# A change to a kernel

A Trainium2 kernel in raw Bass for eight cores. Each change is traced through the code before it is run; then its result is given, and at the end why.

## The inputs

From the reference program:

~~~python
D_MODEL = 1024
BATCH = 16
SEQ = 256
DEPTH = 1
DEC_BATCH = 4
DEC_SEQ = 4096
PAST_LEN = 512
GRID_W = 64
N_ATT_HEADS = 8
DIFF_HEAD_DIM = 64
V_HEAD_DIM = 2 * DIFF_HEAD_DIM
QK_WIDTH = N_ATT_HEADS * 2 * DIFF_HEAD_DIM
D_ATT = N_ATT_HEADS * V_HEAD_DIM
D_LRU = 1024
N_LRU_BLOCKS = 8
LRU_BLOCK = D_LRU // N_LRU_BLOCKS
CONV_WIDTH = 4
LRU_C = 8.0
D_MIX = D_ATT + D_LRU
SPLITS = (QK_WIDTH, 2 * QK_WIDTH, 2 * QK_WIDTH + D_ATT, 2 * QK_WIDTH + 2 * D_ATT, 2 * QK_WIDTH + 2 * D_ATT + D_LRU)
D_IN_TOTAL = 2 * QK_WIDTH + 2 * D_ATT + 2 * D_LRU
ROPE_BASE = 10000.0
Q_BLOCK = 128
EPS = 1e-6
def setup_inputs(seed: int = 0) -> dict:
    key = jax.random.key(seed)
    ks = jax.random.split(key, 32)
    f32 = jnp.float32
    nrm = lambda k, s, sc: jax.random.normal(k, s, f32) * sc
    a0 = jax.random.uniform(ks[20], (DEPTH, 2, D_LRU), f32, 0.9, 0.999)
    s0 = a0 ** (1.0 / LRU_C)
    return {
        "x_prompt": nrm(ks[0], (BATCH, SEQ, D_MODEL), 1.0),
        "x_sample": nrm(ks[1], (DEC_BATCH, DEC_SEQ, D_MODEL), 1.0),
        "cache_k": nrm(ks[2], (DEC_BATCH, DEPTH, PAST_LEN, N_ATT_HEADS, 2 * DIFF_HEAD_DIM), 1.0),
        "cache_v": nrm(ks[3], (DEC_BATCH, DEPTH, PAST_LEN, N_ATT_HEADS, V_HEAD_DIM), 1.0),
        "state_lru": nrm(ks[4], (DEC_BATCH, DEPTH, 2, D_LRU), 0.5),
        "c": nrm(ks[5], (DEC_BATCH, D_MODEL), 1.0),
        "c_ctx": nrm(ks[6], (D_MODEL,), 1.0),
        "w_ada": nrm(ks[7], (DEPTH, D_MODEL, 3 * D_MODEL), 0.5 * D_MODEL ** -0.5),
        "b_ada": nrm(ks[8], (DEPTH, 3 * D_MODEL), 0.02),
        "g_pre": 1.0 + nrm(ks[9], (DEPTH, D_MODEL), 0.02),
        "w_in": nrm(ks[10], (DEPTH, D_MODEL, D_IN_TOTAL), D_MODEL ** -0.5),
        "lambda_q1": nrm(ks[11], (DEPTH, DIFF_HEAD_DIM), 0.1),
        "lambda_k1": nrm(ks[12], (DEPTH, DIFF_HEAD_DIM), 0.1),
        "lambda_q2": nrm(ks[13], (DEPTH, DIFF_HEAD_DIM), 0.1),
        "lambda_k2": nrm(ks[14], (DEPTH, DIFF_HEAD_DIM), 0.1),
        "g_subln": 1.0 + nrm(ks[15], (DEPTH, V_HEAD_DIM), 0.02),
        "conv_w": nrm(ks[16], (DEPTH, CONV_WIDTH, D_LRU), CONV_WIDTH ** -0.5),
        "conv_b": nrm(ks[17], (DEPTH, D_LRU), 0.02),
        "w_rgate": nrm(ks[18], (DEPTH, 2, N_LRU_BLOCKS, LRU_BLOCK, LRU_BLOCK), LRU_BLOCK ** -0.5),
        "b_rgate": nrm(ks[19], (DEPTH, 2, D_LRU), 0.02),
        "w_igate": nrm(ks[21], (DEPTH, 2, N_LRU_BLOCKS, LRU_BLOCK, LRU_BLOCK), LRU_BLOCK ** -0.5),
        "b_igate": nrm(ks[22], (DEPTH, 2, D_LRU), 0.02),
        "lru_lambda": jnp.log(s0) - jnp.log1p(-s0),
        "w_out": nrm(ks[23], (DEPTH, D_MIX, D_MODEL), D_MIX ** -0.5),
        "g_post": 1.0 + nrm(ks[24], (DEPTH, D_MODEL), 0.02),
    }
~~~

## The kernel

This version passes the check below. Parts that the changes do not touch are left out, as marked.

~~~python
import contextlib
import numpy as np
import concourse.bass as bass
import concourse.mybir as mybir
from concourse.bass_utils import run_bass_kernel_spmd
F32 = mybir.dt.float32
BF16 = mybir.dt.bfloat16
AF = mybir.ActivationFunctionType
ALU = mybir.AluOpType
AX = mybir.AxisListType
NCORES = 8
T_S = 4096
# ... lines 13 to 18 stand in the diff
NJ = 8
NU = 146
NJOB = 10
# ... lines 22 to 38 left out
COST = {"K": 1.75, "Q": 1.75, "X": 1.75, "LG": 1.75, "PK": 1.75, "PQ": 1.75, "V": 1.85, "G": 1.85, "PT": 1.8, "C": 1.1,
# ... lines 40 to 44 left out
LRU_AT = [("X", 7, 0), ("X", 6, 3), ("C", 7, 6), ("X", 5, 8), ("C", 6, 11), ("R", 0, 12), ("I", 0, 13), ("X", 4, 15), ("C", 5, 17),
          ("R", 1, 18), ("I", 1, 19), ("R", 2, 21), ("I", 2, 22), ("X", 3, 24), ("C", 4, 27), ("X", 2, 30), ("C", 3, 33),
          ("R", 3, 38), ("I", 3, 39), ("R", 4, 41), ("I", 4, 42), ("X", 1, 44), ("C", 2, 47), ("R", 5, 49), ("I", 5, 50),
          ("X", 0, 52), ("C", 1, 55), ("C", 0, 58), ("R", 6, 64), ("I", 6, 65), ("R", 7, 67), ("I", 7, 68), ("R", 8, 70), ("I", 8, 71),
          ("X", 8, 74), ("LG", 0, 79), ("R", 9, 85), ("I", 9, 86), ("R", 10, 88), ("I", 10, 89), ("R", 11, 91), ("I", 11, 92),
          ("C", 8, 94), ("LG", 1, 98), ("R", 12, 106), ("I", 12, 107), ("R", 13, 109), ("I", 13, 110), ("LG", 2, 103),
          ("LG", 3, 114), ("LG", 4, 122)]
def plan_fill():
# ... lines 53 to 75 left out
    for i in range(20):
        for hc in range(2):
            at = 38 + 3.375 * (2 * i + hc) if i < 16 else NU + 8 + i
            want.append((LAST + at, len(want), "O", i, hc))
# ... lines 80 to 104 left out
def plan_steps():
# ... lines 106 to 117 left out
    for k, (kind, h, n) in enumerate(FILL):
# ... lines 119 to 172 left out
        if kind == "X" and n == 8 and h + 1 < NJ:
            put("POOL", s + 1, "load_wx", h + 1, 0)
        if kind == "LG" and n == 4 and h + 1 < NJ:
            put("POOL", s + 1, "load_wl", h + 1, 0)
        if kind == "I" and n == 13 and h + 1 < NJ:
            put("POOL", s + 1, "load_wt", h + 1, 0)
        if kind == "G" and n == 4 and h + 1 < NH:
            put("POOL", s + 1, "load_wg", h + 1, 0)
        if kind == "CK" and h + 1 < NH:
            put("POOL", s + 1, "load_ck", h + 1, 0)
    for h in range(NH):
        for b in range(5):
            e = pair_end(h, b) + (5 if b == 0 else 1)
            put("DVE", e + 1, "squares", h, b)
            put("POOL", e + 1, "rstd", h, b)
            put("DVE", e + 4, "apply", h, b)
    for h in range(1, NH):
        done = max(slot_of(*f) for f in FILL if f[1] == h - 1 and f[0] in ("Q", "K", "V", "PK", "PQ", "PT"))
        put("POOL", done + 1, "load_wq", h, 0)
        put("POOL", NU * (h - 1) + 131, "load_cv", h, 0)
# ... lines 193 to 197 left out
assert min(slot_of("G", NH - 1, b) for b in range(5)) > WO_SLOT
def bcast_last(ap2, n):
    return bass.AP(ap2.tensor, ap2.offset, list(ap2.ap) + [[0, n]])
# ... lines 201 to 203 left out
def build_program():
    nc = bass.Bass("TRN2", target_bir_lowering=False)
    def din(name, shape, dt=F32):
        return nc.dram_tensor(name, list(shape), dt, kind="ExternalInput").ap()
    def dout(name, shape):
        return nc.dram_tensor(name, list(shape), F32, kind="ExternalOutput").ap()
    xs = din("xs", [T_S, 1024])
    xp = din("xp", [T_P, 1024])
    ck = din("ck", [512, 1024])
# ... lines 213 to 222 stand in the diff
    rope_d = din("rope", [8, 128, 2, 512])
    w_x = din("w_x", [8, 1024, 128])
    w_gl = din("w_gl", [8, 1024, 128])
    w_gate = din("w_gate", [128, 8 * 4 * 128])
    lru_vec = din("lru_vec", [128, 8 * 14])
    w_out = din("w_out", [2048, 1024])
    lam_v = din("lam_v", [128, 256])
    gsub_r = din("gsub_r", [128, 128])
# ... lines 231 to 237 left out
    place = [(nc.sbuf_base + 31) // 32 * 32]
    def sb(name, free, dt):
        n = int(np.prod(free))
        nb = (n * (4 if dt == F32 else 2) + 31) // 32 * 32
        assert place[0] + nb <= nc.sbuf_usable_end, (name, place[0], nb)
        ap = nc.alloc_sbuf_tensor_at(name, [128, n], dt, offset=place[0]).ap()
        place[0] += nb
        if len(free) == 2:
            ap = ap.rearrange("p (a b) -> p a b", a=free[0])
        elif len(free) == 3:
            ap = ap.rearrange("p (a b c) -> p a b c", a=free[0], b=free[1])
        return ap
    ident = sb("ident", [128], BF16)
    pmat = sb("pmat_t", [128], BF16)
    modAB = sb("modAB", [16, 2], F32)
    nlam = sb("nlam", [2], F32)
    gs = sb("gs", [128], F32)
    lvec = sb("lvec", [8, 14], F32)
    lcon = sb("lcon", [8, 8], F32)
    st_out = sb("st_out", [8, 4], F32)
    small = sb("small", [64], F32)
    zero_c = sb("zero_c", [1], F32)
    nhalf = sb("nhalf", [4], F32)
    ht_place = place[0]
    hT = sb("hT", [8, T_S + T_P], BF16)
    after_hT = place[0]
    wq = sb("wq", [8, 384], BF16)
    wga = sb("wga", [8, 128], BF16)
    wx = sb("wx", [8, 128], BF16)
    wgl = sb("wgl", [8, 128], BF16)
# ... lines 268 to 275 stand in the diff
    vp = sb("vp", [4, 130], BF16)
    shared = place[0]
    gatt = [sb("gatt%d" % i, [4, 128], F32) for i in range(2)]
# ... lines 279 to 293 left out
    lru_place = place[0]
# ... lines 295 to 303 left out
    sg = sb("sg", [512], F32)
    lru_b = sb("lru_b", [512], BF16)
    after_lru = place[0]
# ... lines 307 to 326 stand in the diff
    mix7 = [sb("mix7_%d" % i, [512], BF16) for i in range(2)]
    junk = sb("junk", [512], BF16)
    ss_e = sb("ss_e", [20, 2], F32)
    vr_e = sb("vr_e", [20], F32)
    rs_e = sb("rs_e", [20], F32)
    assert place[0] <= after_lru
    place[0] = ht_place
# ... lines 334 to 337 left out
    assert place[0] <= after_hT
# ... lines 339 to 341 left out
    def bank(i):
        return PS[:, i, :] if i < 4 else (PV[:, i - 4, :] if i < 6 else PF[:, i - 6, :])
    def bank_bf(i):
        return bank(i).bitcast(BF16)
# ... lines 346 to 365 left out
    wqkv_v = [w_qkv[h].rearrange("(kc p) n -> p kc n", p=128) for h in range(NH)]
    wga_v = [w_ga[h].rearrange("(kc p) n -> p kc n", p=128) for h in range(NH)]
    wada_v = w_ada.rearrange("(kc p) n -> p kc n", p=128)
    wx_v = [w_x[j].rearrange("(kc p) n -> p kc n", p=128) for j in range(NJ)]
    wgl_v = [w_gl[j].rearrange("(kc p) n -> p kc n", p=128) for j in range(NJ)]
# ... lines 371 to 376 left out
    with contextlib.ExitStack() as st:
        def sem(name):
            return st.enter_context(nc.semaphore(name))
# ... lines 380 to 400 stand in the diff
        s_a_hT = sem("a_hT")
        s_pe_fill = sem("pe_fill")
        s_evac = [sem("evac%d" % i) for i in range(2)]
# ... lines 404 to 411 left out
        s_p_ones = sem("p_ones")
# ... lines 413 to 462 left out
        def gate_of(h, b):
            return gat7[b] if h == NH - 1 else gatt[(5 * h + b) % 2]
        def read_out(e, kind, h, n):
# ... lines 466 to 480 stand in the diff
                    read_out(e, SWAP[kind], h, n)
# ... lines 482 to 488 stand in the diff
            def mix_store(h, b):
                t0 = T_OWN if b == 0 else (b - 1) * 512
                read_out(e, "MT", h, b)
# ... lines 492 to 551 left out
        def pool_program(e):
            e.memset(ident, 0.0).then_inc(s_p_ident, 1)
            e.wait_ge(s_p_ident, 1)
            e.affine_select(out=ident, in_=ident, pattern=[[-1, 128]], compare_op=ALU.not_equal, fill=1.0, base=0,
                            channel_multiplier=1).then_inc(s_p_ident, 1)
            e.memset(zero_c, 0.0).then_inc(s_p_ones, 1)
            e.memset(nhalf, -0.5).then_inc(s_p_ones, 1)
            e.memset(vh[:, :, 128:130], 1.0).then_inc(s_p_ones, 1)
            e.memset(vp[:, :, 128:130], 1.0).then_inc(s_p_ones, 1)
            def load_wq(h):
                if h > 0:
                    e.wait_ge(s_pe_fill, max(FIDX[f] for f in FILL if f[1] == h - 1 and f[0] in ("Q", "K", "V", "PK", "PQ", "PT")) + 1)
                e.dma_start(out=wq, in_=wqkv_v[h], max_dma_last_dim=4096).then_inc(s_d_wq, 16)
            def load_wga(h):
                if h > 0:
                    written(e, "G", h - 1, 4)
                e.dma_start(out=wga, in_=wga_v[h], max_dma_last_dim=4096).then_inc(s_d_wga, 16)
            def load_wx(j):
                if j > 0:
                    written(e, "X", j - 1, 8)
                e.dma_start(out=wx, in_=wx_v[j], max_dma_last_dim=4096).then_inc(s_d_wx, 16)
            def load_wgl(j):
                if j > 0:
                    written(e, "LG", j - 1, 4)
                e.dma_start(out=wgl, in_=wgl_v[j], max_dma_last_dim=4096).then_inc(s_d_wgl, 16)
            def load_wt(j):
                if j > 0:
                    written(e, "I", j - 1, 13)
                e.dma_start(out=wt.rearrange("p a b -> p (a b)"), in_=w_gate[:, j * 512:(j + 1) * 512], max_dma_last_dim=4096).then_inc(s_d_wt, 16)
            def load_ck(h):
                if h > 0:
                    written(e, "CK", h - 1, 0)
                e.dma_start(out=ckb, in_=ck_v[:, :, h * 128:(h + 1) * 128], max_dma_last_dim=4096).then_inc(s_d_ck, 16)
            def load_cv(h):
# ... lines 586 to 604 stand in the diff
                r = RIDX[SWAP[kind], h, g]
                read_out(e, kind, h, g)
                if h > 0:
# ... lines 608 to 612 left out
                e.tensor_tensor(dst, rt1, rt2, ALU.add).then_inc(s_p_rope, 1)
            def gate_scale(h, b):
# ... lines 615 to 617 left out
                e.tensor_tensor(ga, ga, bcast_mid(gs, 4), ALU.mult).then_inc(s_p_gg, 1)
            def sub_rstd(h, b):
# ... lines 620 to 623 left out
                e.tensor_scalar(vr_j, ss_j, 1.0 / 128, EPS, ALU.mult, ALU.add).then_inc(s_p_vr, 1)
# ... lines 625 to 627 left out
                e.tensor_tensor(rs_j, vr_j, nhalf, ALU.pow).then_inc(s_p_rs, 1)
# ... lines 629 to 637 left out
            def gate_square(j, s):
# ... lines 639 to 642 left out
                e.tensor_tensor(Mset[k % NSET], Aset[k % NSET], Aset[k % NSET], ALU.mult).then_inc(s_p_M, 1)
            def load_wO():
                e.wait_ge(s_v_lo, 5 * NJ)
                e.wait_ge(s_d_lo, 16 * 5 * NJ)
                for c4 in range(4):
                    e.dma_start(out=wO[:, c4 * 4:(c4 + 1) * 4, :], in_=wout_v[:, c4 * 4:(c4 + 1) * 4, :],
                                max_dma_last_dim=4096).then_inc(s_d_wO, 16)
            def out_rstd(i):
                e.wait_ge(s_a_so, 2 * i + 2)
                e.tensor_tensor(vr_e[:, i:i + 1], ss_e[:, i, 0:1], ss_e[:, i, 1:2], ALU.add).then_inc(s_p_ve, 1)
                e.wait_ge(s_p_ve, 2 * i + 1)
                e.tensor_scalar(vr_e[:, i:i + 1], vr_e[:, i:i + 1], 1.0 / 1024, EPS, ALU.mult, ALU.add).then_inc(s_p_ve, 1)
                e.wait_ge(s_p_ve, 2 * i + 2)
                e.tensor_tensor(rs_e[:, i:i + 1], vr_e[:, i:i + 1], nhalf[:, 0:1], ALU.pow).then_inc(s_p_ro, 1)
            def out_add(i):
                e.wait_ge(s_v_yt, i + 1)
                e.wait_ge(s_d_xr[i % 4], 16 * (i // 4 + 1))
                e.tensor_tensor(yt[i % 4], yt[i % 4], xr[i % 4], ALU.add).then_inc(s_p_yt, 1)
            def add_states(j, n):
                c = G_ORDER[n]
                if c == 8:
                    e.wait_ge(s_v_st, 4 * (j + 1))
                    e.tensor_tensor(hf[0], hf[0], hf[1], ALU.add).then_inc(s_p_hs, 1)
# ... lines 666 to 672 stand in the diff
                        rope_add(n[0], h, n[1])
                    elif step == "ub":
                        chunk_bf16(h, n)
# ... lines 676 to 681 left out
                    elif step == "rstd":
                        sub_rstd(h, n)
                    elif step == "load_wq":
                        load_wq(h)
                    elif step == "load_wg":
                        load_wga(h)
                    elif step == "load_wx":
                        load_wx(h)
                    elif step == "load_wl":
                        load_wgl(h)
                    elif step == "load_wt":
                        load_wt(h)
                    elif step == "load_ck":
                        load_ck(h)
                    elif step == "load_cv":
                        load_cv(h)
# ... lines 698 to 700 left out
                        out_rstd(h)
                    elif step == "out_add":
                        out_add(h)
# ... lines 704 to 748 stand in the diff
                p, job, t, nt = unit(u)
                if U >= 2:
                    e.wait_ge(s_a_E, U - 1)
# ... lines 752 to 760 left out
                for kk in range(2):
                    for m in range(2):
                        x = mm(bank(2 * (U % 2) + m)[:, kk * 256:(kk + 1) * 256], kt_ap(job, 2 * t + kk)[m * 64:(m + 1) * 64, :],
                               q_ap(job)[m * 64:(m + 1) * 64, :], True, True)
                x.then_inc(s_pe_S, 1)
            def values(U):
# ... lines 767 to 769 left out
                if U == 0:
                    e.wait_ge(s_p_ones, 4)
# ... lines 772 to 779 left out
                for kk in range(2):
                    for m in range(2):
                        for qs in range(2):
                            x = mm(region(2 * m + qs), Et[U % 3][:, m, kk * 256 + qs * 128:kk * 256 + (qs + 1) * 128], v_ap(job, 2 * t + kk),
# ... lines 784 to 788 left out
            def project(k, w, c):
                for kc in range(8):
                    x = mm(fbank(k), w[:, kc, :], hT[:, kc, hcols(c)], kc == 0, kc == 7)
                x.then_inc(s_pe_fill, 1)
            def project_tiles(k, w, cols, n):
                for ii, c in enumerate(cols):
                    for kc in range(8):
                        x = mm(fbank(k)[:, ii * n:(ii + 1) * n], hT[:, kc, c], w[:, kc, :], kc == 0 and ii == 0, kc == 7, True)
                x.then_inc(s_pe_fill, 1)
            def rope_swap(k, kind, h, g):
                read_out(e, SWAP[kind], h, g)
                mm(fbank(k), pmat, qb, True, True).then_inc(s_pe_fill, 1)
            def cache_k(k, h):
                e.wait_ge(s_d_ck, 16 * (h + 1))
                for t in range(4):
                    x = e.transpose(out=fbank(k).bitcast(BF16)[:, t * 128:(t + 1) * 128], in_=ckb[:, t, :], identity=ident)
                x.then_inc(s_pe_fill, 1)
            def mix_transposes(k, h, b):
                e.wait_ge(s_v_att, 5 * h + b + 1)
                for ii in range(4):
                    x = e.transpose(out=fbank(k).bitcast(BF16)[:, ii * 128:(ii + 1) * 128], in_=att_b[:, ii, :], identity=ident)
# ... lines 810 to 822 left out
            def lru_gate(k, j, s, which):
                c, d = DC[s]
                e.wait_ge(s_p_ub, 9 * j + C_ORDER.index(c) + 1)
                mm(fbank(k), wt[:, 2 * d + which, :], ub[uslot(c)], True, True).then_inc(s_pe_fill, 1)
            def project_out(k, i, hc):
# ... lines 828 to 831 left out
                for c in range(15):
                    mm(fbank(k), mt[b % 2][:, c, cols], wO[:, c if c < 7 else c + 1, hc * 512:(hc + 1) * 512], c == 0, False)
                read_out(e, "MT", NH - 1, b)
                mm(fbank(k), mix7[b % 2][:, cols], wO[:, 7, hc * 512:(hc + 1) * 512], False, True).then_inc(s_pe_fill, 1)
            def fill(k):
# ... lines 837 to 856 left out
                elif kind == "X":
# ... lines 858 to 871 left out
            e.wait_ge(s_d_pmat, 16)
# ... lines 873 to 878 left out
                while k < NF and FILL_SLOT[k] == U:
                    fill(k)
                    k += 1
# ... lines 882 to 902 stand in the diff
                e.wait_ge(s_v_mod, 3)
                e.wait_ge(s_pe_tr, 4 * g + 4)
                for kc in (2, 3):
                    x = act(hT[:, kc, g * 512:(g + 1) * 512], bank_bf(pb + 1)[:, (kc % 2) * 512:(kc % 2) * 512 + 512], AF.Identity,
                            modAB[:, 8 + kc, j:j + 1], modAB[:, kc, j:j + 1])
                x.then_inc(s_a_hT, 1)
# ... lines 909 to 915 stand in the diff
                if U >= 3:
                    e.wait_ge(s_pe_AV, U - 2)
                b = 2 * (U % 2)
                act(Et[U % 3].rearrange("p a b -> p (a b)"), PS[:, b:b + 2, :].rearrange("p a b -> p (a b)"), AF.Exp, 0.125).then_inc(s_a_E, 1)
# ... lines 920 to 927 left out
            def lru_r(j, s):
# ... lines 929 to 934 left out
                act(Aset[k % NSET], fbank(f), AF.Tanh, 0.5, lcon[:, j, d:d + 1]).then_inc(s_evac[f % 2], 1)
            def lru_i(j, s):
# ... lines 937 to 940 left out
                act(Iset[k % NSET], fbank(f), AF.Tanh, 0.5, lcon[:, j, 2 + d:3 + d]).then_inc(s_evac[f % 2], 1)
                read_out(e, "R", j, s)
                act(Aset[k % NSET], Aset[k % NSET], AF.Exp, lcon[:, j, 4 + d:5 + d], lcon[:, j, 4 + d:5 + d]).then_inc(s_a_ex, 1)
            def roots(j, q):
                for s in BATCHES[q]:
                    k = NDC * j + s
                    e.wait_ge(s_p_M, k + 1)
                    act(Mset[k % NSET], Mset[k % NSET], AF.Sqrt, -1.0, 1.0).then_inc(s_a_sq, 1)
# ... lines 949 to 952 left out
            def out_squares(i, hc):
                written(e, "O", i, hc)
                if 2 * i + hc > 0:
                    e.wait_ge(s_a_so, 2 * i + hc)
                e.activation(out=junk, in_=fbank(FIDX["O", i, hc]), func=AF.Square, scale=1.0, bias=0.0,
                             accum_out=ss_e[:, i, hc:hc + 1]).then_inc(s_a_so, 1)
# ... lines 959 to 973 left out
                        out_squares(h, n)
        def vector_program(e):
            e.wait_ge(s_a_cs, 1)
# ... lines 977 to 1001 stand in the diff
                e.wait_ge(s_pe_tr, 4 * g + 4)
                for kc in (0, 1, 4, 5, 6, 7):
# ... lines 1004 to 1028 stand in the diff
                written(e, kind, h, g)
                if r > 0:
                    pk, ph, pg = ROPES[r - 1]
# ... lines 1032 to 1035 left out
                e.tensor_tensor(rt1, fbank(k), tab[r % 2][:, 0, :], ALU.mult).then_inc(s_evac[k % 2], 1)
            def rope_second(kind, h, g):
                k, r = FIDX[kind, h, g], RIDX[SWAP[kind], h, g]
                written(e, kind, h, g)
                e.tensor_tensor(rt2, fbank(k), tab[r % 2][:, 1, :], ALU.mult).then_inc(s_evac[k % 2], 1)
# ... lines 1041 to 1070 left out
            def gate(h, b):
# ... lines 1072 to 1075 left out
                e.scalar_tensor_tensor(ga, ga, 1.0, fbank(k), ALU.add, ALU.mult).then_inc(s_evac[k % 2], 1)
# ... lines 1077 to 1082 left out
            def finish_job(h, p):
# ... lines 1084 to 1091 left out
                e.reciprocal(rden, a_[:, :, 128]).then_inc(s_v_rd, 1)
                e.wait_ge(s_v_rd, n + 1)
                e.tensor_scalar(rden[:, 2:4], rden[:, 2:4], nlam[:, 0:1], None, ALU.mult).then_inc(s_v_rd2, 1)
                for qs in range(2):
                    e.tensor_scalar(a_[:, qs, 0:128], a_[:, qs, 0:128], rden[:, qs:qs + 1], None, ALU.mult).then_inc(s_v_o1, 1)
                e.wait_ge(s_v_rd2, n + 1)
                for qs in range(2):
                    e.wait_ge(s_v_o1, 2 * n + qs + 1)
                    e.scalar_tensor_tensor(o_j[:, 2 * (p % 2) + qs, :], a_[:, 2 + qs, 0:128], rden[:, 2 + qs:3 + qs], a_[:, qs, 0:128],
                                           ALU.mult, ALU.add).then_inc(s_v_o, 1)
            def sub_squares(h, b):
# ... lines 1103 to 1106 left out
                e.tensor_tensor(osq, o_j, o_j, ALU.mult).then_inc(s_v_osq, 1)
# ... lines 1108 to 1110 left out
                e.tensor_reduce(ss_j, osq, AX.X, ALU.add).then_inc(s_v_ss, 1)
# ... lines 1112 to 1147 left out
            def take_conv(j, c):
# ... lines 1149 to 1156 left out
                e.tensor_scalar(uf[uslot(c)], fbank(k), lvec[:, j, 5:6], None, ALU.add).then_inc(s_evac[k % 2], 1)
            def gated_input(j, s):
# ... lines 1159 to 1161 left out
                e.scalar_tensor_tensor(Iset[k % NSET], Iset[k % NSET], 1.0, uf[uslot(c)], ALU.add, ALU.mult).then_inc(s_v_iu, 1)
            def scan(j, s):
# ... lines 1164 to 1168 left out
                e.tensor_tensor(I_, I_, Mset[k % NSET], ALU.mult).then_inc(s_v_im, 1)
# ... lines 1170 to 1183 left out
                elif d == 0:
# ... lines 1185 to 1187 left out
                    e.tensor_tensor_scan(hf[c % 2], A_, I_, init, ALU.mult, ALU.add).then_inc(s_v_sc, 1)
                else:
                    init = lcon[:, j, 7:8] if c == 7 else hb[(c + 1) % 4][:, 0:1]
                    e.tensor_tensor_scan(hb[c % 4][:, ::-1], A_[:, ::-1], I_[:, ::-1], init, ALU.mult, ALU.add).then_inc(s_v_sc, 1)
            def prompt_states(j):
                e.wait_ge(s_v_sc, NDC * j + 14)
                for q in range(2):
                    e.tensor_scalar(st_out[:, j, 2 * q:2 * q + 1], hf[0][:, q * 256 + 255:q * 256 + 256], 0.5, None, ALU.mult).then_inc(s_v_st, 1)
                    e.tensor_scalar(st_out[:, j, 2 * q + 1:2 * q + 2], hf[1][:, q * 256:q * 256 + 1], 0.5, None, ALU.mult).then_inc(s_v_st, 1)
            def gate_path(j, n):
                k = FIDX["LG", j, n]
                e.wait_ge(s_a_gg, 5 * j + n + 1)
                e.scalar_tensor_tensor(sg, sg, 1.0, fbank(k), ALU.add, ALU.mult).then_inc(s_evac[k % 2], 1)
            def lru_out(j, n):
# ... lines 1202 to 1207 left out
                e.scalar_tensor_tensor(lru_b, hf[0] if c == 8 else hb[c], 0.25, sg, ALU.mult, ALU.mult).then_inc(s_v_lo, 1)
            def take_out(i, hc):
                k = FIDX["O", i, hc]
                e.wait_ge(s_a_so, 2 * i + hc + 1)
                if i >= 4:
                    e.wait_ge(s_d_y[i % 4], 16 * (i // 4))
                e.tensor_copy(yt[i % 4][:, hc * 512:(hc + 1) * 512], fbank(k)).then_inc(s_evac[k % 2], 1)
            def out_scale(i):
# ... lines 1216 to 1221 left out
                e.scalar_tensor_tensor(yt[i % 4], yt[i % 4], rs_e[:, i:i + 1], Gs[:, j, :], ALU.mult, ALU.mult).then_inc(s_v_yt, 1)
# ... lines 1223 to 1276 left out
def _rope_tables(rev):
    s = np.arange(T_S)
    t = (T_S - 1 - s) if rev else s
    row = (t // 64).astype(np.float32)
    col = (t % 64).astype(np.float32)
    inv = (np.float32(10000.0) ** (-np.arange(16, dtype=np.float32) * np.float32(2.0) / np.float32(32))).astype(np.float32)
    cos = np.zeros((128, T_S), np.float32)
    ssin = np.zeros((128, T_S), np.float32)
    for jj in range(128):
        d = jj % 64
        pos = row if d < 32 else col
        ang = (pos * inv[d % 16]).astype(np.float32)
        cos[jj] = np.cos(ang)
        sgn = -1.0 if (d % 32) < 16 else 1.0
        ssin[jj] = sgn * np.sin(ang)
    return np.ascontiguousarray(np.stack([cos.reshape(128, 8, 512), ssin.reshape(128, 8, 512)], axis=2).transpose(1, 0, 2, 3))
def kernel(x_prompt, x_sample, cache_k, cache_v, state_lru, c, c_ctx, w_ada, b_ada, g_pre, w_in,
           lambda_q1, lambda_k1, lambda_q2, lambda_k2, g_subln, conv_w, conv_b,
           w_rgate, b_rgate, w_igate, b_igate, lru_lambda, w_out, g_post):
    f = lambda a: np.ascontiguousarray(np.asarray(a, dtype=np.float32))
    x_prompt, x_sample, cache_k, cache_v, state_lru = map(f, (x_prompt, x_sample, cache_k, cache_v, state_lru))
    c, c_ctx, w_ada, b_ada, g_pre, w_in = map(f, (c, c_ctx, w_ada, b_ada, g_pre, w_in))
    w_out, g_post, g_subln, conv_w, conv_b = map(f, (w_out, g_post, g_subln, conv_w, conv_b))
# ... lines 1300 to 1305 left out
    perm = np.array([jj + 16 if (jj % 32) < 16 else jj - 16 for jj in range(128)])
    pmat = np.zeros((128, 128), np.float32)
    pmat[perm, np.arange(128)] = 1.0
    w_qkv = np.empty((8, 1024, 384), np.float32)
    w_ga = np.empty((8, 1024, 128), np.float32)
    w_x = np.empty((8, 1024, 128), np.float32)
    w_gl = np.empty((8, 1024, 128), np.float32)
    for h in range(8):
# ... lines 1314 to 1317 left out
        w_qkv[h] = np.concatenate([q, k, v], axis=1)
        w_ga[h] = g
        w_x[h] = W[:, 4096 + h * 128:4096 + (h + 1) * 128]
# ... lines 1321 to 1330 stand in the diff
    in_maps = []
    for core in range(NCORES):
        b, half = core // 2, core % 2
# ... lines 1334 to 1339 left out
        cs = np.stack([c[b].reshape(8, 128).T, c_ctx.reshape(8, 128).T], axis=-1)
        taps = np.zeros((5, 1024), np.float32)
# ... lines 1342 to 1347 left out
        lru_vec = np.stack([col(vv) for vv in vecs], axis=-1)
        wg = np.stack([w_rgate[0, df], w_igate[0, df], w_rgate[0, db], w_igate[0, db]], axis=1)
        wg = np.ascontiguousarray(wg.transpose(2, 0, 1, 3)).reshape(128, 8 * 4 * 128)
# ... lines 1351 to 1357 stand in the diff
    res = run_bass_kernel_spmd(nc, in_maps, core_ids=list(range(NCORES)))
    y_prompt = np.empty((16, 256, 1024), np.float32)
    y_sample = np.empty((4, 4096, 1024), np.float32)
    new_k = np.empty((16, 1, 256, 8, 128), np.float32)
    new_v = np.empty((16, 1, 256, 8, 128), np.float32)
    new_st = np.empty((16, 1, 2, 1024), np.float32)
    for core in range(NCORES):
# ... lines 1365 to 1372 left out
        yp = r["y_p"].reshape(2, 256, 1024)
        nkk = r["nk"].reshape(2, 256, 8, 128)
        nvv = r["nv"].reshape(2, 256, 8, 128)
# ... lines 1376 to 1380 left out
        st = r["nst"].reshape(128, 8, 2, 2)
        for s in range(2):
            sf = st[:, :, s, 0].T.reshape(1024)
            sb = st[:, :, s, 1].T.reshape(1024)
# ... lines 1385 to 1389 left out
~~~

## The check

Each version is built for the chip and then run in the instruction-level simulator with its race detector on. The run must end, and the outputs must be finite and agree with the reference within bounds. A version can fail by a data race, a semaphore race, a deadlock, NaN or inf, wrong values, a read of memory that it has not written, or a refusal by the build. The simulator fills memory that was never written with NaN and refuses most reads of bytes that still belong to an earlier tile.

## Change 1, to the kernel above

~~~diff
--- before.py
+++ after.py
@@ -13,6 +13,7 @@
 T_OWN = 2048
 T_P = 512
 NTOK = T_OWN + T_P
+NXT = 8
 EPS = 1e-6
 LAM_INIT = 0.2
 NH = 8
@@ -213,10 +214,9 @@
     cv = din("cv", [512, 1024])
     cs_d = din("cs", [128, 16])
     w_ada = din("w_ada", [1024, 3072])
-    bada_ss = din("bada_ss", [128, 16])
-    bada_g = din("bada_g", [128, 1024])
+    bada_r = din("bada_r", [2, 3072])
     gpre_c = din("gpre_c", [128, 8])
-    gpost_r = din("gpost_r", [128, 1024])
+    gpost_r = din("gpost_r", [2, 1024])
     w_qkv = din("w_qkv", [8, 1024, 384])
     w_ga = din("w_ga", [8, 1024, 128])
     pmat_d = din("pmat", [128, 128])
@@ -268,8 +268,10 @@
     wt = sb("wt", [4, 128], BF16)
     tab = [sb("tab%d" % i, [2, 512], F32) for i in range(2)]
     ckb = sb("ckb", [4, 128], BF16)
+    kt_place = place[0]
     kT = sb("kT", [512 + T_S], BF16)
     qT = sb("qT", [T_OWN], BF16)
+    after_qT = place[0]
     vh = sb("vh", [36, 130], BF16)
     kTp = sb("kTp", [T_P], BF16)
     qTp = sb("qTp", [T_P], BF16)
@@ -307,20 +309,25 @@
     place[0] = shared
     cs_t = sb("cs_t", [8, 2], F32)
     cs_a = sb("cs_a", [8, 2], F32)
-    csb = sb("csb", [8, 2, 128], F32)
-    bss = sb("bss", [16], F32)
     gpre_t = sb("gpre_t", [8], F32)
-    bg_t = sb("bg_t", [1024], F32)
-    gpo_t = sb("gpo_t", [1024], F32)
     lam_t = sb("lam_t", [4, 64], F32)
     lam_p = sb("lam_p", [2, 64], F32)
     lsp = sb("lsp", [8, 2], F32)
+    pick = sb("pick", [2, 128], F32)
+    one2 = sb("one2", [2], F32)
+    modrow = sb("modrow", [3072], F32)
+    wa = [sb("wa%d" % i, [8, 384], F32) for i in range(2)]
+    xt = [sb("xt%d" % i, [1024], F32) for i in range(NXT)]
+    xn = [sb("xn%d" % i, [1024], BF16) for i in range(4)]
+    sqj = sb("sqj", [1024], BF16)
+    ssq = sb("ssq", [36], F32)
+    var = sb("var", [36], F32)
+    rstd = sb("rstd", [36], F32)
+    assert place[0] <= nc.sbuf_usable_end
+    place[0] = kt_place
     Gs0 = sb("Gs0", [2, 1024], F32)
-    wa = [sb("wa%d" % i, [8, 256], F32) for i in range(2)]
-    xt = [sb("xt%d" % i, [1024], F32) for i in range(6)]
-    xn = [sb("xn%d" % i, [1024], BF16) for i in range(4)]
-    ssq = sb("ssq", [40], F32)
-    rstd = sb("rstd", [40], F32)
+    gpo_t = sb("gpo_t", [1024], F32)
+    assert place[0] <= after_qT
     place[0] = lru_place
     wO = sb("wO", [16, 1024], BF16)
     gat7 = [sb("gat7_%d" % i, [4, 128], F32) for i in range(5)]
@@ -380,21 +387,27 @@
         s_bar = sem("bar")
         s_d_par = sem("d_par")
         s_d_wa = [sem("d_wa%d" % i) for i in range(2)]
-        s_d_xt = [sem("d_xt%d" % i) for i in range(6)]
+        s_d_xt = [sem("d_xt%d" % i) for i in range(NXT)]
+        s_d_cs = sem("d_cs")
         s_d_pmat = sem("d_pmat")
         s_d_gs = sem("d_gs")
         s_p_ident = sem("p_ident")
         s_a_cs = sem("a_cs")
         s_v_cs = sem("v_cs")
         s_pe_mod = sem("pe_mod")
+        s_v_row = sem("v_row")
+        s_v_pick = sem("v_pick")
+        s_pe_col = sem("pe_col")
         s_v_mod = sem("v_mod")
+        s_v_grow = sem("v_grow")
+        s_pe_gb = sem("pe_gb")
         s_v_gs = sem("v_gs")
         s_v_lam = sem("v_lam")
         s_a_lam = sem("a_lam")
         s_a_lsp = sem("a_lsp")
         s_a_ssq = sem("a_ssq")
-        s_a_rt = sem("a_rt")
-        s_v_rc = sem("v_rc")
+        s_p_var = sem("p_var")
+        s_p_rstd = sem("p_rstd")
         s_v_xn = sem("v_xn")
         s_pe_tr = sem("pe_tr")
         s_v_hT = sem("v_hT")
@@ -466,15 +479,17 @@
             k = FIDX[kind, h, n]
             e.wait_ge(s_evac[k % 2], k // 2 + 1)
         def sync_program(e):
-            for t_, d_ in ((cs_t.rearrange("p a b -> p (a b)"), cs_d), (bss, bada_ss), (gpre_t, gpre_c), (bg_t, bada_g),
-                           (gpo_t, gpost_r), (lam_t.rearrange("p a b -> p (a b)"), lam_v), (gs, gsub_r),
-                           (lvec.rearrange("p a b -> p (a b)"), lru_vec)):
-                e.dma_start(out=t_, in_=d_).then_inc(s_d_par, 16)
+            e.dma_start(out=cs_t.rearrange("p a b -> p (a b)"), in_=cs_d).then_inc(s_d_cs, 16)
+            e.dma_start(out=modrow[0:2, :], in_=bada_r).then_inc(s_d_par, 16)
             for ti in range(36):
-                if ti >= 6:
-                    e.wait_ge(s_v_xn, ti - 5)
+                if ti == NXT:
+                    for t_, d_ in ((gpre_t, gpre_c), (gpo_t[0:2, :], gpost_r), (lam_t.rearrange("p a b -> p (a b)"), lam_v), (gs, gsub_r),
+                                   (lvec.rearrange("p a b -> p (a b)"), lru_vec)):
+                        e.dma_start(out=t_, in_=d_).then_inc(s_d_par, 16)
+                if ti >= NXT:
+                    e.wait_ge(s_v_xn, ti - NXT + 1)
                 src = xs[ti * 128:(ti + 1) * 128, :] if ti < 32 else xp[(ti - 32) * 128:(ti - 31) * 128, :]
-                e.dma_start(out=xt[ti % 6], in_=src).then_inc(s_d_xt[ti % 6], 16)
+                e.dma_start(out=xt[ti % NXT], in_=src).then_inc(s_d_xt[ti % NXT], 16)
             def load_table(r):
                 if r >= 2:
                     kind, h, n = ROPES[r - 2]
@@ -482,7 +497,7 @@
                 e.dma_start(out=tab[r % 2], in_=rope_d[ROPES[r][2]]).then_inc(s_d_tab[r % 2], 16)
             load_table(0)
             load_table(1)
-            e.wait_ge(s_v_gs, 16)
+            e.wait_ge(s_v_gs, 4)
             e.dma_start(out=gs_d, in_=Gs0.rearrange("p a b -> p (a b)")).then_inc(s_d_gs, 16)
             e.wait_ge(s_d_gs, 16)
             border(e, 1)
@@ -586,19 +601,28 @@
                 if h > 0:
                     e.wait_ge(s_pe_AV, NU * (h - 1) + 2 + 18 * 7 + 2)
                 e.dma_start(out=vh[:, 0:4, 0:128], in_=cv_v[:, :, h * 128:(h + 1) * 128], max_dma_last_dim=4096).then_inc(s_d_cv, 16)
-            for pi in range(12):
+            def token_rstd(g):
+                e.wait_ge(s_a_ssq, 4 * g + 4)
+                e.tensor_scalar(var[:, 4 * g:4 * g + 4], ssq[:, 4 * g:4 * g + 4], 1.0 / 1024, EPS, ALU.mult, ALU.add).then_inc(s_p_var, 1)
+                e.wait_ge(s_p_var, g + 1)
+                e.tensor_tensor(rstd[:, 4 * g:4 * g + 4], var[:, 4 * g:4 * g + 4], nhalf, ALU.pow).then_inc(s_p_rstd, 1)
+            e.wait_ge(s_p_ones, 4)
+            for pi in range(8):
                 if pi >= 2:
                     e.wait_ge(s_pe_mod, pi - 1)
-                e.dma_start(out=wa[pi % 2], in_=wada_v[:, :, pi * 256:(pi + 1) * 256]).then_inc(s_d_wa[pi % 2], 16)
-                if pi == 7:
-                    e.dma_start(out=pmat, in_=pmat_d, max_dma_last_dim=4096).then_inc(s_d_pmat, 16)
-                    load_wq(0)
-                    load_ck(0)
-                    load_cv(0)
-                    load_wga(0)
-                    load_wx(0)
-                    load_wgl(0)
-                    load_wt(0)
+                e.dma_start(out=wa[pi % 2], in_=wada_v[:, :, pi * 384:(pi + 1) * 384]).then_inc(s_d_wa[pi % 2], 16)
+                if pi in (3, 5):
+                    token_rstd(pi // 2 - 1)
+            e.dma_start(out=pmat, in_=pmat_d, max_dma_last_dim=4096).then_inc(s_d_pmat, 16)
+            load_wq(0)
+            load_ck(0)
+            load_cv(0)
+            load_wga(0)
+            load_wx(0)
+            load_wgl(0)
+            load_wt(0)
+            for g in range(2, 9):
+                token_rstd(g)
             border(e, 1)
             e.memset(xl, 0.0).then_inc(s_p_xl0, 1)
             def rope_add(kind, h, g):
@@ -666,7 +690,6 @@
                 else:
                     e.wait_ge(s_v_sc, NDC * j + PIECE[c, 0] + 1)
                     e.tensor_tensor(hb[c], hf[c % 2], hb[c], ALU.add).then_inc(s_p_hs, 1)
-            e.wait_ge(s_p_ones, 4)
             for U in range(U_MIN, U_MAX):
                 for step, h, n in STEPS["POOL"].get(U, []):
                     if step == "rope":
@@ -704,45 +727,59 @@
         def tensor_program(e):
             def mm(out, lhsT, rhs, start, stop, skip=False):
                 return e.matmul(out, lhsT=lhsT, rhs=rhs, start=start, stop=stop, skip_group_check=skip)
-            def mod_shift_scale(pi):
+            def mod_rows(pi, b):
                 e.wait_ge(s_d_wa[pi % 2], 16 * (pi // 2 + 1))
-                for o2 in range(2):
-                    oc = pi * 2 + o2
-                    for kc in range(8):
-                        i = mm(bank(7)[:, oc * 2:oc * 2 + 2], wa[pi % 2][:, kc, o2 * 128:(o2 + 1) * 128], cs_a[:, kc, :], kc == 0, kc == 7)
+                for kc in range(8):
+                    i = mm(bank(b)[0:2, 0:384], cs_a[:, kc, :], wa[pi % 2][:, kc, :], kc == 0, kc == 7)
                 i.then_inc(s_pe_mod, 1)
-            def mod_gate(pi):
-                e.wait_ge(s_d_wa[pi % 2], 16 * (pi // 2 + 1))
+            def mod_columns():
+                e.wait_ge(s_v_row, 6)
+                for oc in range(16):
+                    i = mm(bank(5)[:, oc * 2:oc * 2 + 2], modrow[0:2, oc * 128:(oc + 1) * 128], one2[0:2, :], oc == 0, oc == 15, True)
+                i.then_inc(s_pe_col, 1)
+            def gate_broadcast():
+                e.wait_ge(s_v_grow, 1)
                 for j in range(2):
-                    if pi > 8:
-                        e.wait_ge(s_v_gs, 4 * (pi - 9) + 2 * j + 1)
-                    for kc in range(8):
-                        i = mm(bank(j)[:, 0:256], csb[:, kc, j, :], wa[pi % 2][:, kc, :], kc == 0, kc == 7)
-                i.then_inc(s_pe_mod, 1)
-            def h_transposes(g, i):
-                ti = 4 * g + i
-                pb = (g % 2) * 4
-                if i == 0 and g >= 2:
+                    for hc in range(2):
+                        i = mm(bank(4 + 2 * j + hc), pick[0:2, j, :], modrow[0:2, 2048 + hc * 512:2560 + hc * 512], True, True)
+                i.then_inc(s_pe_gb, 1)
+            def group_free(g):
+                if g >= 2:
                     e.wait_ge(s_v_hT, g - 1)
                     e.wait_ge(s_a_hT, g - 1)
-                if ti == 4:
+            def h_transposes(g):
+                pb = (g % 2) * 4
+                group_free(g)
+                if g == 1:
                     e.wait_ge(s_v_mod, 1)
-                e.wait_ge(s_v_xn, ti + 1)
-                for kc in range(8):
-                    x = e.transpose(out=bank_bf(pb + kc // 2)[:, (kc % 2) * 512 + i * 128:(kc % 2) * 512 + (i + 1) * 128],
-                                    in_=xn[i][:, kc * 128:(kc + 1) * 128], identity=ident)
-                x.then_inc(s_pe_tr, 1)
-            e.wait_ge(s_v_cs, 3)
-            for pi in range(8):
-                mod_shift_scale(pi)
+                for i in range(4):
+                    e.wait_ge(s_v_xn, 4 * g + i + 1)
+                    for kc in range(8):
+                        x = e.transpose(out=bank_bf(pb + kc // 2)[:, (kc % 2) * 512 + i * 128:(kc % 2) * 512 + (i + 1) * 128],
+                                        in_=xn[i][:, kc * 128:(kc + 1) * 128], identity=ident)
+                    x.then_inc(s_pe_tr, 1)
+            e.wait_ge(s_v_cs, 2)
+            for pi in range(6):
+                if pi >= 2:
+                    e.wait_ge(s_v_row, pi - 1)
+                mod_rows(pi, 6 + pi % 2)
+            e.wait_ge(s_v_pick, 2)
+            mod_columns()
             e.wait_ge(s_p_ident, 2)
             for g in range(9):
-                for i in range(4):
-                    h_transposes(g, i)
-            e.wait_ge(s_v_hT, 9)
-            e.wait_ge(s_a_hT, 9)
-            for pi in range(8, 12):
-                mod_gate(pi)
+                if g == 3:
+                    group_free(3)
+                    mod_rows(6, 4)
+                    e.wait_ge(s_v_row, 7)
+                elif g == 4:
+                    group_free(4)
+                    mod_rows(7, 0)
+                    e.wait_ge(s_v_row, 8)
+                elif g == 5:
+                    group_free(5)
+                    gate_broadcast()
+                    e.wait_ge(s_v_gs, 4)
+                h_transposes(g)
             border(e, 1)
             def scores(U):
                 h, u = divmod(U, NU)
@@ -882,21 +919,20 @@
         def scalar_program(e):
             def act(out, in_, func, scale=1.0, bias=0.0):
                 return e.activation(out=out, in_=in_, func=func, scale=scale, bias=bias)
-            e.wait_ge(s_d_par, 128)
+            e.wait_ge(s_d_cs, 16)
             act(cs_a, cs_t, AF.Tanh, 0.5).then_inc(s_a_cs, 1)
-            e.wait_ge(s_v_lam, 2)
-            act(small[:, 2:4], small[:, 0:2], AF.Exp).then_inc(s_a_lam, 1)
-            act(lsp, lvec[:, :, 10:12], AF.Exp, -1.0).then_inc(s_a_lsp, 1)
-            e.wait_ge(s_a_lsp, 1)
-            act(lsp, lsp, AF.Ln, 1.0, 1.0).then_inc(s_a_lsp, 1)
+            def lambdas():
+                e.wait_ge(s_v_lam, 2)
+                act(small[:, 2:4], small[:, 0:2], AF.Exp).then_inc(s_a_lam, 1)
+                act(lsp, lvec[:, :, 10:12], AF.Exp, -1.0).then_inc(s_a_lsp, 1)
+                e.wait_ge(s_a_lsp, 1)
+                act(lsp, lsp, AF.Ln, 1.0, 1.0).then_inc(s_a_lsp, 1)
             def square_sum(ti):
-                e.wait_ge(s_d_xt[ti % 6], 16 * (ti // 6 + 1))
-                if ti >= 4:
-                    e.wait_ge(s_pe_tr, ti - 3)
-                e.activation(out=xn[ti % 4], in_=xt[ti % 6], func=AF.Square, scale=1.0, bias=0.0,
+                e.wait_ge(s_d_xt[ti % NXT], 16 * (ti // NXT + 1))
+                if ti > 0:
+                    e.wait_ge(s_a_ssq, ti)
+                e.activation(out=sqj, in_=xt[ti % NXT], func=AF.Square, scale=1.0, bias=0.0,
                              accum_out=ssq[:, ti:ti + 1]).then_inc(s_a_ssq, 1)
-                e.wait_ge(s_a_ssq, ti + 1)
-                act(ssq[:, ti:ti + 1], ssq[:, ti:ti + 1], AF.Sqrt, 1.0 / 1024, EPS).then_inc(s_a_rt, 1)
             def modulate(g):
                 j = 0 if g < 8 else 1
                 pb = (g % 2) * 4
@@ -909,7 +945,12 @@
             for g in range(9):
                 for i in range(4):
                     square_sum(4 * g + i)
-                modulate(g)
+                if g == 2:
+                    lambdas()
+                if g >= 2:
+                    modulate(g - 2)
+            modulate(7)
+            modulate(8)
             border(e, 1)
             def weights(U):
                 e.wait_ge(s_pe_S, U + 1)
@@ -977,25 +1018,32 @@
             e.scalar_tensor_tensor(cs_a, cs_a, 1.0, cs_t, ALU.add, ALU.mult).then_inc(s_v_cs, 1)
             e.wait_ge(s_v_cs, 1)
             e.tensor_scalar(cs_a, cs_a, 0.5, None, ALU.mult).then_inc(s_v_cs, 1)
-            e.wait_ge(s_v_cs, 2)
-            e.tensor_copy(csb, bcast_last(cs_a.rearrange("p a b -> p (a b)"), 128).rearrange("p (a b) c -> p a b c", a=8)).then_inc(s_v_cs, 1)
-            e.tensor_tensor(lam_p, lam_t[:, 0:2, :], lam_t[:, 2:4, :], ALU.mult).then_inc(s_v_lam, 1)
-            e.wait_ge(s_v_lam, 1)
-            e.tensor_reduce(small[:, 0:2], lam_p, AX.X, ALU.add).then_inc(s_v_lam, 1)
-            e.wait_ge(s_a_lam, 1)
-            e.tensor_tensor(small[:, 4:5], small[:, 2:3], small[:, 3:4], ALU.subtract).then_inc(s_v_lam, 1)
-            e.wait_ge(s_v_lam, 3)
-            e.tensor_scalar(nlam[:, 0:1], small[:, 4:5], LAM_INIT, -1.0, ALU.add, ALU.mult).then_inc(s_v_lam, 1)
-            e.tensor_scalar(gs, gs, (1.0 - LAM_INIT) * 0.5, None, ALU.mult)
-            e.tensor_scalar(lcon[:, :, 0:4], lvec[:, :, 6:10], 0.5, None, ALU.mult)
-            e.wait_ge(s_a_lsp, 2)
-            e.tensor_scalar(lcon[:, :, 4:6], lsp, -4.0, None, ALU.mult)
-            e.tensor_scalar(lcon[:, :, 6:8], lvec[:, :, 12:14], 2.0, None, ALU.mult)
+            e.wait_ge(s_p_ident, 2)
+            e.tensor_copy(one2[0:2, :], ident[0:2, 0:2]).then_inc(s_v_pick, 1)
+            e.tensor_copy(pick[0:2, :, :], bcast_last(ident[0:2, 0:2], 128)).then_inc(s_v_pick, 1)
+            def lambdas():
+                e.wait_ge(s_d_par, 96)
+                e.tensor_tensor(lam_p, lam_t[:, 0:2, :], lam_t[:, 2:4, :], ALU.mult).then_inc(s_v_lam, 1)
+                e.wait_ge(s_v_lam, 1)
+                e.tensor_reduce(small[:, 0:2], lam_p, AX.X, ALU.add).then_inc(s_v_lam, 1)
+                e.wait_ge(s_a_lam, 1)
+                e.tensor_tensor(small[:, 4:5], small[:, 2:3], small[:, 3:4], ALU.subtract).then_inc(s_v_lam, 1)
+                e.wait_ge(s_v_lam, 3)
+                e.tensor_scalar(nlam[:, 0:1], small[:, 4:5], LAM_INIT, -1.0, ALU.add, ALU.mult).then_inc(s_v_lam, 1)
+                e.tensor_scalar(gs, gs, (1.0 - LAM_INIT) * 0.5, None, ALU.mult)
+                e.tensor_scalar(lcon[:, :, 0:4], lvec[:, :, 6:10], 0.5, None, ALU.mult)
+                e.wait_ge(s_a_lsp, 2)
+                e.tensor_scalar(lcon[:, :, 4:6], lsp, -4.0, None, ALU.mult)
+                e.tensor_scalar(lcon[:, :, 6:8], lvec[:, :, 12:14], 2.0, None, ALU.mult)
             def normalise(ti):
-                e.wait_ge(s_a_rt, ti + 1)
-                e.reciprocal(rstd[:, ti:ti + 1], ssq[:, ti:ti + 1]).then_inc(s_v_rc, 1)
-                e.wait_ge(s_v_rc, ti + 1)
-                e.tensor_scalar(xn[ti % 4], xt[ti % 6], rstd[:, ti:ti + 1], None, ALU.mult).then_inc(s_v_xn, 1)
+                e.wait_ge(s_p_rstd, ti // 4 + 1)
+                if ti >= 4:
+                    e.wait_ge(s_pe_tr, ti - 3)
+                e.tensor_scalar(xn[ti % 4], xt[ti % NXT], rstd[:, ti:ti + 1], None, ALU.mult).then_inc(s_v_xn, 1)
+            def take_rows(pi, b):
+                e.wait_ge(s_pe_mod, pi + 1)
+                row = modrow[0:2, pi * 384:(pi + 1) * 384]
+                e.tensor_tensor(row, bank(b)[0:2, 0:384], row, ALU.add).then_inc(s_v_row, 1)
             def modulate(g):
                 j = 0 if g < 8 else 1
                 pb = (g % 2) * 4
@@ -1004,25 +1052,38 @@
                     x = e.tensor_scalar(hT[:, kc, g * 512:(g + 1) * 512], bank_bf(pb + kc // 2)[:, (kc % 2) * 512:(kc % 2) * 512 + 512],
                                         modAB[:, 8 + kc, j:j + 1], modAB[:, kc, j:j + 1], ALU.mult, ALU.add)
                 x.then_inc(s_v_hT, 1)
-            e.wait_ge(s_pe_mod, 8)
-            e.tensor_tensor(modAB, bank(7)[:, 0:32].rearrange("p (a b) -> p a b", b=2), bcast_last(bss, 2), ALU.add).then_inc(s_v_mod, 1)
+            e.wait_ge(s_d_par, 16)
+            for pi in range(2):
+                take_rows(pi, 6 + pi % 2)
+            for i in range(4):
+                normalise(i)
+            for pi in range(2, 6):
+                take_rows(pi, 6 + pi % 2)
+            lambdas()
+            e.wait_ge(s_pe_col, 1)
+            e.tensor_copy(modAB, bank(5)[:, 0:32].rearrange("p (a b) -> p a b", b=2)).then_inc(s_v_mod, 1)
             e.wait_ge(s_v_mod, 1)
             e.tensor_scalar(modAB[:, 8:16, :], modAB[:, 8:16, :], 1.0, None, ALU.add).then_inc(s_v_mod, 1)
             e.wait_ge(s_v_mod, 2)
             e.tensor_tensor(modAB[:, 8:16, :], modAB[:, 8:16, :], bcast_last(gpre_t, 2), ALU.mult).then_inc(s_v_mod, 1)
             e.wait_ge(s_v_mod, 3)
             for g in range(9):
-                for i in range(4):
-                    normalise(4 * g + i)
-                modulate(g)
-            for q in range(4):
-                e.wait_ge(s_pe_mod, 9 + q)
-                for j in range(2):
-                    gsl = Gs0[:, j, q * 256:(q + 1) * 256]
-                    k = 4 * q + 2 * j
-                    e.tensor_tensor(gsl, bank(j)[:, 0:256], bg_t[:, q * 256:(q + 1) * 256], ALU.add).then_inc(s_v_gs, 1)
-                    e.wait_ge(s_v_gs, k + 1)
-                    e.tensor_tensor(gsl, gsl, gpo_t[:, q * 256:(q + 1) * 256], ALU.mult).then_inc(s_v_gs, 1)
+                if g > 0:
+                    for i in range(4):
+                        normalise(4 * g + i)
+                    modulate(g - 1)
+                if g == 3:
+                    take_rows(6, 4)
+                elif g == 4:
+                    take_rows(7, 0)
+                    e.wait_ge(s_v_row, 8)
+                    e.tensor_tensor(modrow[0:2, 2048:3072], modrow[0:2, 2048:3072], gpo_t[0:2, :], ALU.mult).then_inc(s_v_grow, 1)
+                elif g == 5:
+                    e.wait_ge(s_pe_gb, 1)
+                    for j in range(2):
+                        for hc in range(2):
+                            e.tensor_copy(Gs0[:, j, hc * 512:(hc + 1) * 512], bank(4 + 2 * j + hc)).then_inc(s_v_gs, 1)
+            modulate(8)
             border(e, 1)
             def rope_first(kind, h, g):
                 k, r = FIDX[kind, h, g], RIDX[kind, h, g]
@@ -1321,10 +1382,9 @@
         w_gl[h] = W[:, 5120 + h * 128:5120 + (h + 1) * 128]
     col = lambda vec: np.ascontiguousarray(vec.reshape(-1, 128).T)
     rep = lambda vec: np.ascontiguousarray(np.broadcast_to(vec[None, :], (128, vec.shape[0])))
-    bada_ss = col(b_ada[0, 0:2048])
-    bada_g = rep(b_ada[0, 2048:3072])
+    bada_r = np.ascontiguousarray(np.broadcast_to(b_ada[0][None, :], (2, 3072)))
     gpre_c = col(g_pre[0])
-    gpost_r = rep(g_post[0])
+    gpost_r = np.ascontiguousarray(np.broadcast_to(g_post[0][None, :], (2, 1024)))
     gsub_r = rep(g_subln[0])
     lam_v = np.ascontiguousarray(np.broadcast_to(np.concatenate([lq1[0], lq2[0], lk1[0], lk2[0]])[None, :], (128, 256)))
     ropes = {False: _rope_tables(False), True: _rope_tables(True)}
@@ -1351,7 +1411,7 @@
         in_maps.append({
             "xs": np.ascontiguousarray(xs), "xp": np.ascontiguousarray(xpp.reshape(T_P, 1024)),
             "ck": np.ascontiguousarray(cache_k[b, 0].reshape(512, 1024)), "cv": np.ascontiguousarray(cache_v[b, 0].reshape(512, 1024)),
-            "cs": np.ascontiguousarray(cs.reshape(128, 16)), "w_ada": w_ada[0], "bada_ss": bada_ss, "bada_g": bada_g,
+            "cs": np.ascontiguousarray(cs.reshape(128, 16)), "w_ada": w_ada[0], "bada_r": bada_r,
             "gpre_c": gpre_c, "gpost_r": gpost_r, "w_qkv": w_qkv, "w_ga": w_ga, "pmat": pmat, "rope": ropes[rev], "w_x": w_x, "w_gl": w_gl,
             "w_gate": wg, "lru_vec": np.ascontiguousarray(lru_vec.reshape(128, 8 * 14)), "w_out": w_out[0], "lam_v": lam_v, "gsub_r": gsub_r,
         })
~~~

### Trace

1. The diff, hunk by hunk.
- `NXT = 8`: depth of the `xt` ring and of `s_d_xt`.
- Inputs: `bada_r` [2,3072] replaces two bias tensors; `gpost_r` becomes [2,1024].
- SBUF: `pick`, `one2`, `modrow`, `sqj`, `var` are new; `wa` widens to 384; `Gs0` and `gpo_t` move over `kT`/`qT`.
- Semaphores: `s_d_cs`, `s_v_row`, `s_v_pick`, `s_pe_col`, `s_v_grow`, `s_pe_gb`, `s_p_var`, `s_p_rstd` are new; `s_a_rt` and `s_v_rc` go.
- sync: `cs` on `s_d_cs`; `modrow` on `s_d_par`; five more parameter loads on `s_d_par` at `ti == NXT`; `s_v_gs` target 4.
- Pool: eight `wa` pieces, `token_rstd`, moved `s_p_ones` wait.
- PE: row-form modulation in banks 6, 7, 4, 0, columns in bank 5, gate broadcast in banks 4 to 7.
- Scalar: `lambdas` at g=2, square sums, `modulate` two groups behind.
- Vector: `take_rows`, `lambdas`, `normalise`, `modulate` one group behind.
- Host: matching arrays.

2. Space. Before `shared`: constants 2336, `hT` 73728, four weights 12288, `wt` 1024, `tab` 8192, `ckb` 1024, `kT` 9216, `qT` 4096, `vh` 9376, `kTp`+`qTp` 2048, `vp` 1056: 124384. The new set-up block: small items with `pick` 2816, `modrow` 12288, `wa` 24576, `xt` 32768, `xn` 8192, `sqj` 2048, three statistics 480: 83168. The sum is 207552 plus `nc.sbuf_base`. The Trainium skill's SBUF page gives about 208 KiB usable, 212992, so 5440 bytes remain for the base, which is not printed. `Gs0` + `gpo_t` is 12288 against 13312 of `kT`+`qT`. No refusal is visible.

3. Are `Gs0` and `gpo_t` overwritten early? The Q and K projections follow `border`. Sync waits `s_d_gs` 16 before its own `border(e, 1)`. `load_cv(0)` targets `vh` and `load_ck(0)` targets `ckb`, both outside the overlay.

4. Are the new operands right? `mod_rows` has `lhsT` [128,2], `rhs` [128,384], output [2,384]: 1536 bytes, one bank. In `mod_columns`, contraction over 2 partitions with the identity gives out[p,j] = modrow[j, oc*128+p], which is the old `modAB` layout. Only oc=0 has start; the others write disjoint columns whose bits are clear, so they overwrite. `pick[k,j,m]` = ident[k,j], so `gate_broadcast` copies row j to 128 partitions, 512 fp32 per bank. `one2` and `pick` follow `s_p_ident` 2, and PE waits `s_v_pick` 2. `take_rows` has one PSUM and one SBUF input. Pool's pow uses SBUF only. All legal and arithmetically equal to the old form.

5. Who writes `modrow` before `take_rows` reads it? The writer is `e.dma_start(out=modrow[0:2, :], in_=bada_r).then_inc(s_d_par, 16)`. The reader waits `e.wait_ge(s_d_par, 16)`. What else adds to `s_d_par` while that wait is open?
Sync by hand: `cs` load, `modrow` load, then ti=0..7 with no wait. At ti=8 the test `if ti == NXT` comes first: `gpre_t`, `gpo_t`, `lam_t`, `gs`, `lvec` are issued, each +16 on `s_d_par`. Only after them stands `e.wait_ge(s_v_xn, ti - NXT + 1)`, that is 1.
So six DMAs with one semaphore can be in flight, none waiting for the vector engine or for `modrow`.

6. Does anything close that? Queue position does not: the DMA page says that completion is not FIFO per issuing engine and that two in-flight DMAs sharing a semaphore can meet a wait before the first has landed. The other wait in `take_rows`, `s_pe_mod`, descends from `wa` and `cs` loads (`s_d_cs`, Pool's `s_d_wa`), neither of which follows `modrow`. Nor does `s_a_cs`, because scalar now waits only `s_d_cs`. Hence value 16 may come from `gpre_t` or from a mix of partial counts. `modrow` spans only two partitions, a shape that uses few engines, while `gpre_t` spans 128. The consequence would be a sum on bytes that the bias load has not yet written, or a sum overwritten by it. The old code waited for the total, 128; the new `s_d_par` 96 in `lambdas` is likewise a total, and sound. The 16 wait is not.

7. Other start-up order: a deadlock? Pool at pi=3 waits `s_pe_mod` 2, then `token_rstd(0)` waits `s_a_ssq` 4, from xt 0..3. PE pi=2 waits `s_v_row` 1, which vector gives before `normalise(0)`. At pi=5 `token_rstd(1)` needs ssq 8, from xt 0..7, all loaded unconditionally. pi=7 waits `s_pe_mod` 6, which needs `wa` pieces 0..5 and rows 0..3. Scalar's `lambdas` follow ti=8..11, whose loads need `s_v_xn` 1..4, given before vector enters `lambdas`. The chain runs.

8. Middle groups. PE at g=3: `group_free(3)` needs hT counts 2, then bank 4 takes row piece 6 and PE waits `s_v_row` 7. Vector reaches `take_rows(6, 4)` after `normalise` 12..15 (`s_pe_tr` up to 12) and `modulate(2)`, all served by groups already transposed. g=4 does the same with bank 0 and row 8. At g=5, `group_free(5)` frees banks 4..7 (both counts 4), `s_v_grow` 1 precedes the broadcast, and `s_v_gs` 4 precedes the next transposes. Bank 5's columns are protected by `s_v_mod` 1 at g=1, banks 6 and 7 by `s_v_row` 6. At g=8 `normalise(35)` needs `s_pe_tr` 32, group 7, which needs hT 6: available.

9. Rings. xt slot reuse at ti waits for xn of ti-8; the square of that tile precedes it through ssq, `s_p_rstd`, xn. `xn` waits `s_pe_tr` ti-3. `sqj` is serialised by `s_a_ssq`. `gpo_t` and `gpre_t` are covered by 96. `lvec` on scalar is covered through `s_v_lam` 2. The removed tail waits `s_v_hT` 9 and `s_a_hT` 9 now rest on each engine's `border`, whose body is left out; vector and scalar finish `modulate(8)` before it.

10. Weighing. The banks, the arithmetic and the wait chains hold together. The one open place is `s_d_par` 16, reachable by six concurrent loads and met at the very start of the vector program. It is first a wait that different increments can meet; the unordered access to `modrow` is its consequence. The forecast is a semaphore race; the remaining doubt is whether the detector treats loads of one queue as finishing in order.

Verdict before the run: it fails with a semaphore race (chance of passing: 22 in 100).

### Result

The version failed with a semaphore race.

~~~text
SemaphoreRace: SP (I-181) increments semaphore 101:d_par from 16 to 32 and is not ordered after DVE (I-33262)'s wait for it >= 16, which can be met by SP (I-172) (incremented it to 16) and also by this update: on hardware the wait may pass after either.
~~~

## Trying a fix

Steps 5 and 6 found it. On `d_par`, I-172 fits the `modrow` load (0 to 16) and I-181, nine DMAs later, `gpre_t` (16 to 32); I-33262 is the vector's `e.wait_ge(s_d_par, 16)`. The bias load needs its own semaphore, making the total 80.

~~~diff
--- before.py
+++ after.py
@@ -390,4 +390,5 @@
         s_d_xt = [sem("d_xt%d" % i) for i in range(NXT)]
         s_d_cs = sem("d_cs")
+        s_d_bada = sem("d_bada")
         s_d_pmat = sem("d_pmat")
         s_d_gs = sem("d_gs")
@@ -481,5 +482,5 @@
         def sync_program(e):
             e.dma_start(out=cs_t.rearrange("p a b -> p (a b)"), in_=cs_d).then_inc(s_d_cs, 16)
-            e.dma_start(out=modrow[0:2, :], in_=bada_r).then_inc(s_d_par, 16)
+            e.dma_start(out=modrow[0:2, :], in_=bada_r).then_inc(s_d_bada, 16)
             for ti in range(36):
                 if ti == NXT:
@@ -1023,5 +1024,5 @@
             e.tensor_copy(pick[0:2, :, :], bcast_last(ident[0:2, 0:2], 128)).then_inc(s_v_pick, 1)
             def lambdas():
-                e.wait_ge(s_d_par, 96)
+                e.wait_ge(s_d_par, 80)
                 e.tensor_tensor(lam_p, lam_t[:, 0:2, :], lam_t[:, 2:4, :], ALU.mult).then_inc(s_v_lam, 1)
                 e.wait_ge(s_v_lam, 1)
@@ -1053,5 +1054,5 @@
                                         modAB[:, 8 + kc, j:j + 1], modAB[:, kc, j:j + 1], ALU.mult, ALU.add)
                 x.then_inc(s_v_hT, 1)
-            e.wait_ge(s_d_par, 16)
+            e.wait_ge(s_d_bada, 16)
             for pi in range(2):
                 take_rows(pi, 6 + pi % 2)
~~~

Only the `modrow` load adds to the new semaphore, so 16 means that the bias has landed. The five later loads still total 80, and no load follows them on `s_d_par`. One semaphore is added and no wait chain changes. The risks are a wait on `s_d_par` in a left-out line and a second fault that the first one hid, perhaps around the shortened tail before `border`. Both look small against the chains that steps 7 to 9 follow. Chance of passing: 85 in 100.

The patched version passed the check.

The run confirms that the program passes once the `modrow` load has its own semaphore and the other five loads are awaited at 80; the patched version was not run on a chip. The patch cures the fault: the wait for 16 now counts one load only. It adds no order beyond that, gives up no overlap and no part of the change, and costs one semaphore. No other printed place shows the slip.

## Why change 1 failed

The rule is the check's: among DMA loads on one semaphore, an increment that a wait for at least a count did not count is safe only if it is ordered after the wait or after the increments that the wait counted. Before the change the wait was for the whole total, `e.wait_ge(s_d_par, 128)`, eight loads, with the vector behind `s_a_cs`.

A chip could meet the fault too: by the DMA page's engine rule a two-row load uses at most two engines, so sequencer writes supply at least 14 of its 16 counts, and counts of `gpre_t` can make up the rest before the bias has landed. Wrong bias on a chip: not run.

The trace in hindsight. Steps 5 and 6 decided it.

The recount of step 2 holds: 124384 + 83168 = 207552 bytes, 5440 left for the base. In the failing version the 96 in `lambdas` was a true total of six loads.

The patched version keeps the layout, banks, rings and start-up order of steps 2 to 4 and 7 to 9. Its pass settles, for the check only, the unprinted SBUF base in step 2 and the left-out `border` body in step 9. Step 10's doubt about the detector is answered by the message, not by the pass: loads issued in order on SP were not taken as finishing in order.

To carry over. When a wait counts only some of the DMA loads on a semaphore, as when a wait for the total is split, check that each later load's increments are ordered after that wait or after the increments that it counted; if they are ordered after neither, give the early load its own semaphore or add one of those two orders.
